# Building the one-hot matrices for the dense gate formation: work split between the vector, scalar and pool engines, and the source of the transposed expert choices

A Trainium2 kernel in raw Bass, reviewed for correctness before it was run.

## The reference

~~~python
import jax, jax.numpy as jnp
from jax import lax
import numpy as np
D_MODEL = 1024
BATCH = 1
SEQ = 128
DEPTH = 2
DEC_BATCH = 1
DEC_SEQ = 512
PAST_LEN = 128
GRID_W = 64
CHUNK = 128
D_MIX = D_MODEL
D_GMLP = D_MIX // 2
D_MLSTM = D_MIX - D_GMLP
H_GMLP = 4
H_MLSTM = 4
DH = D_MLSTM // H_MLSTM
CONV_K = 3
N_KEYS = 128
N_EXPERTS = N_KEYS * N_KEYS
PEER_HEADS = 8
PEER_TOPK = 16
D_KEY = 256
D_HALF = D_KEY // 2
N_GATES = 4 * H_MLSTM
D_IN = 2 * D_GMLP + 4 * D_MLSTM + N_GATES
SPLITS = [D_GMLP, 2 * D_GMLP, 2 * D_GMLP + 2 * D_MLSTM, 2 * D_GMLP + 3 * D_MLSTM, 2 * D_GMLP + 4 * D_MLSTM]
EPS = 1e-6
kernel_name = 'hybrid_gmlp_mlstm_peer_diffusion_step'
def rmsnorm(x, w=None):
    xf = x.astype(jnp.float32)
    y = xf * lax.rsqrt(jnp.mean(xf * xf, axis=-1, keepdims=True) + EPS)
    if w is not None:
        y = y * w.astype(jnp.float32)
    return y.astype(x.dtype)
def modulation(cond, w_mod, b_mod):
    m = jax.nn.silu(cond) @ w_mod + b_mod
    return jnp.split(m[:, None, :], 6, axis=-1)
def conv_ctx(x, w):
    S = x.shape[1]
    xp = jnp.pad(x, ((0, 0), (1, 1), (0, 0)))
    return sum(xp[:, j:j + S] * w[1, j] for j in range(CONV_K))
def conv_grid(x, w):
    B, S, C = x.shape
    rows = S // GRID_W
    xp = jnp.pad(x.reshape(B, rows, GRID_W, C), ((0, 0), (1, 1), (1, 1), (0, 0)))
    y = sum(xp[:, i:i + rows, j:j + GRID_W] * w[i, j] for i in range(CONV_K) for j in range(CONV_K))
    return y.reshape(B, S, C)
def chunk_gmlp(u, v, w_s, b_s):
    B, S, _ = u.shape
    nc = S // CHUNK
    vh = rmsnorm(v.reshape(B, S, H_GMLP, D_GMLP // H_GMLP)).reshape(B, nc, CHUNK, H_GMLP, D_GMLP // H_GMLP)
    mixed = jnp.einsum('hts,bcshd->bcthd', w_s, vh) + b_s.T[:, :, None]
    return u * mixed.reshape(B, S, D_GMLP)
def mlstm_scan(q, k, v, ig, lf, C0, n0, m0):
    B, H, S, _ = q.shape
    nc = S // CHUNK
    def to_chunks(a):
        return jnp.moveaxis(a.reshape(B, H, nc, CHUNK, *a.shape[3:]), 2, 0)
    xs = (to_chunks(q), to_chunks(k), to_chunks(v), to_chunks(ig), to_chunks(lf))
    causal = jnp.tril(jnp.ones((CHUNK, CHUNK), dtype=bool))
    def step(carry, inp):
        C, n, m = carry
        qc, kc, vc, ic, fc = inp
        b = jnp.cumsum(fc, axis=-1)
        dmat = jnp.where(causal, b[..., :, None] - b[..., None, :] + ic[..., None, :], -jnp.inf)
        prior = b + m[..., None]
        m_t = jnp.maximum(prior, jnp.max(dmat, axis=-1))
        w_intra = jnp.exp(dmat - m_t[..., None])
        w_prior = jnp.exp(prior - m_t)
        s = jnp.einsum('bhtd,bhsd->bhts', qc, kc) * w_intra
        num = w_prior[..., None] * jnp.einsum('bhtd,bhde->bhte', qc, C) + jnp.einsum('bhts,bhse->bhte', s, vc)
        den = w_prior * jnp.einsum('bhtd,bhd->bht', qc, n) + jnp.sum(s, axis=-1)
        h = num / jnp.maximum(jnp.abs(den), jnp.exp(-m_t))[..., None]
        bL = b[..., -1]
        log_end = bL[..., None] - b + ic
        m_new = jnp.maximum(bL + m, jnp.max(log_end, axis=-1))
        w_end = jnp.exp(log_end - m_new[..., None])
        decay = jnp.exp(bL + m - m_new)
        C_new = decay[..., None, None] * C + jnp.einsum('bhs,bhsd,bhse->bhde', w_end, kc, vc)
        n_new = decay[..., None] * n + jnp.einsum('bhs,bhsd->bhd', w_end, kc)
        return (C_new, n_new, m_new), h
    init = (C0.astype(jnp.float32), n0.astype(jnp.float32), m0.astype(jnp.float32))
    (C, n, m), hs = lax.scan(step, init, xs)
    return jnp.moveaxis(hs, 0, 2).reshape(B, H, S, DH), C, n, m
def token_mixers(h, conv_fn, C0, n0, m0, w_in, b_gate, conv_w, w_s, b_s, norm_w, w_out):
    B, S, _ = h.shape
    u, vs, qk, v, o, g = jnp.split(h @ w_in, SPLITS, axis=-1)
    y_a = chunk_gmlp(u, vs, w_s, b_s)
    q, k = jnp.split(jax.nn.silu(conv_fn(qk, conv_w)), 2, axis=-1)
    def heads(a):
        return a.reshape(B, S, H_MLSTM, DH).transpose(0, 2, 1, 3).astype(jnp.float32)
    q, k, v = heads(q), heads(k) * (DH ** -0.5), heads(v)
    gates = (g.reshape(B, S, 4, H_MLSTM).astype(jnp.float32) + b_gate.astype(jnp.float32)).transpose(2, 0, 3, 1)
    ig_f, lf_f = gates[0], jax.nn.log_sigmoid(gates[1])
    ig_b, lf_b = gates[2], jax.nn.log_sigmoid(gates[3])
    h_f, Cf, nf, mf = mlstm_scan(q, k, v, ig_f, lf_f, C0[:, 0], n0[:, 0], m0[:, 0])
    rev = lambda a: jnp.flip(a, axis=2)
    h_b, Cb, nb, mb = mlstm_scan(rev(q), rev(k), rev(v), rev(ig_b), rev(lf_b), C0[:, 1], n0[:, 1], m0[:, 1])
    hm = (h_f + rev(h_b)).transpose(0, 2, 1, 3)
    hm = rmsnorm(hm).reshape(B, S, D_MLSTM) * norm_w.astype(jnp.float32)
    y_b = hm.astype(h.dtype) * jax.nn.sigmoid(o)
    out = jnp.concatenate([y_a, y_b], axis=-1) @ w_out
    return out, (jnp.stack([Cf, Cb], axis=1), jnp.stack([nf, nb], axis=1), jnp.stack([mf, mb], axis=1))
def peer(h, w_pq, sub_keys, expert_u, expert_v):
    B, S, D = h.shape
    t = h.reshape(-1, D)
    T = t.shape[0]
    qh = (t @ w_pq).reshape(T, PEER_HEADS, 2, D_HALF).astype(jnp.float32)
    scores = jnp.einsum('thpd,hpkd->thpk', qh, sub_keys.astype(jnp.float32))
    s_top, i_top = lax.top_k(scores, PEER_TOPK)
    cand = s_top[:, :, 0, :, None] + s_top[:, :, 1, None, :]
    cand_idx = i_top[:, :, 0, :, None] * N_KEYS + i_top[:, :, 1, None, :]
    best, pos = lax.top_k(cand.reshape(T, PEER_HEADS, -1), PEER_TOPK)
    idx = jnp.take_along_axis(cand_idx.reshape(T, PEER_HEADS, -1), pos, axis=-1)
    gate = jax.nn.softmax(best, axis=-1).astype(h.dtype)
    def block(args):
        tb, ib, gb = args
        act = jax.nn.gelu(jnp.einsum('td,thkd->thk', tb, expert_u[ib]))
        return jnp.einsum('thk,thkd->td', gb * act, expert_v[ib])
    nb = T // CHUNK
    out = lax.map(block, (t.reshape(nb, CHUNK, D), idx.reshape(nb, CHUNK, PEER_HEADS, PEER_TOPK),
                          gate.reshape(nb, CHUNK, PEER_HEADS, PEER_TOPK)))
    return out.reshape(B, S, D)
def layer(x, mod, conv_fn, C0, n0, m0, w_in, b_gate, conv_w, w_s, b_s, norm_w, w_out,
          peer_wq, peer_keys, peer_u, peer_v):
    sh1, sc1, g1, sh2, sc2, g2 = mod
    hin = rmsnorm(x) * (1 + sc1) + sh1
    mix, state = token_mixers(hin, conv_fn, C0, n0, m0, w_in, b_gate, conv_w, w_s, b_s, norm_w, w_out)
    x = x + g1 * mix
    hin = rmsnorm(x) * (1 + sc2) + sh2
    x = x + g2 * peer(hin, peer_wq, peer_keys, peer_u, peer_v)
    return x, state
def setup_inputs(seed: int = 0) -> dict:
    key = jax.random.key(seed)
    ks = jax.random.split(key, 24)
    nrm = lambda k, shape, s: s * jax.random.normal(k, shape, jnp.float32)
    f_off = jnp.linspace(3.0, 6.0, H_MLSTM)
    z_off = jnp.zeros((H_MLSTM,), jnp.float32)
    gate_off = jnp.stack([z_off, f_off, z_off, f_off])
    return {
        'x_prompt': nrm(ks[0], (BATCH, SEQ, D_MODEL), 1.0),
        'x_sample': nrm(ks[1], (DEC_BATCH, DEC_SEQ, D_MODEL), 1.0),
        'state_C': nrm(ks[2], (DEC_BATCH, DEPTH, 2, H_MLSTM, DH, DH), DH ** -0.5),
        'state_n': nrm(ks[3], (DEC_BATCH, DEPTH, 2, H_MLSTM, DH), 1.0),
        'state_m': nrm(ks[4], (DEC_BATCH, DEPTH, 2, H_MLSTM), 0.5),
        'c': nrm(ks[5], (DEC_BATCH, D_MODEL), 1.0),
        'c_ctx': nrm(ks[6], (D_MODEL,), 1.0),
        'w_mod': nrm(ks[7], (DEPTH, D_MODEL, 6 * D_MODEL), 0.5 * D_MODEL ** -0.5),
        'b_mod': nrm(ks[8], (DEPTH, 6 * D_MODEL), 0.02),
        'w_in': nrm(ks[9], (DEPTH, D_MODEL, D_IN), D_MODEL ** -0.5),
        'b_gate': gate_off[None] + nrm(ks[10], (DEPTH, 4, H_MLSTM), 0.1),
        'conv_w': nrm(ks[11], (DEPTH, CONV_K, CONV_K, 2 * D_MLSTM), 0.3),
        'w_s': nrm(ks[12], (DEPTH, H_GMLP, CHUNK, CHUNK), CHUNK ** -0.5),
        'b_s': 1.0 + nrm(ks[13], (DEPTH, H_GMLP, CHUNK), 0.1),
        'mlstm_norm_w': 1.0 + nrm(ks[14], (DEPTH, D_MLSTM), 0.05),
        'w_out': nrm(ks[15], (DEPTH, D_MIX, D_MODEL), D_MIX ** -0.5),
        'peer_wq': nrm(ks[16], (DEPTH, D_MODEL, PEER_HEADS * D_KEY), D_MODEL ** -0.5),
        'peer_keys': nrm(ks[17], (DEPTH, PEER_HEADS, 2, N_KEYS, D_HALF), D_HALF ** -0.5),
        'peer_u': nrm(ks[18], (DEPTH, N_EXPERTS, D_MODEL), D_MODEL ** -0.5),
        'peer_v': nrm(ks[19], (DEPTH, N_EXPERTS, D_MODEL), 0.5),
        'final_norm_w': 1.0 + nrm(ks[20], (D_MODEL,), 0.05),
    }
def reference(x_prompt, x_sample, state_C, state_n, state_m, c, c_ctx, w_mod, b_mod, w_in, b_gate,
              conv_w, w_s, b_s, mlstm_norm_w, w_out, peer_wq, peer_keys, peer_u, peer_v, final_norm_w):
    B = x_prompt.shape[0]
    zC = jnp.zeros((B, 2, H_MLSTM, DH, DH), jnp.float32)
    zn = jnp.zeros((B, 2, H_MLSTM, DH), jnp.float32)
    zm = jnp.zeros((B, 2, H_MLSTM), jnp.float32)
    xp, xs = x_prompt, x_sample
    new_C, new_n, new_m = [], [], []
    for l in range(DEPTH):
        params = (w_in[l], b_gate[l], conv_w[l], w_s[l], b_s[l], mlstm_norm_w[l], w_out[l],
                  peer_wq[l], peer_keys[l], peer_u[l], peer_v[l])
        mod_ctx = modulation(c_ctx[None], w_mod[l], b_mod[l])
        mod_lat = modulation(c, w_mod[l], b_mod[l])
        xp, (Cl, nl, ml) = layer(xp, mod_ctx, conv_ctx, zC, zn, zm, *params)
        xs, _ = layer(xs, mod_lat, conv_grid, state_C[:, l], state_n[:, l], state_m[:, l], *params)
        new_C.append(Cl)
        new_n.append(nl)
        new_m.append(ml)
    y_prompt = rmsnorm(xp, final_norm_w)
    y_sample = rmsnorm(xs, final_norm_w)
    new_state_C = jnp.stack(new_C, axis=1).astype(x_prompt.dtype)
    new_state_n = jnp.stack(new_n, axis=1).astype(x_prompt.dtype)
    new_state_m = jnp.stack(new_m, axis=1).astype(x_prompt.dtype)
    return (y_prompt, y_sample, new_state_C, new_state_n, new_state_m)
_drawn_inputs = setup_inputs
def setup_inputs(seed=0):
    import zlib
    import numpy as np
    out = dict(_drawn_inputs(seed))
    spreads = {}
    factors = {'state_C': 4.438, 'state_n': 4.2, 'state_m': 6.365, 'mlstm_norm_w': 4.339}
    for name, (base, spread) in spreads.items():
        noise = np.random.default_rng([zlib.crc32(name.encode()), seed]).standard_normal(out[name].shape)
        drawn = base * np.exp(spread * noise) if base else spread * noise
        out[name] = __import__('jax').numpy.asarray(drawn.astype(out[name].dtype))
    for name, factor in factors.items():
        out[name] = (out[name] * factor).astype(out[name].dtype)
    return out
~~~

## The kernel before

This version passed the check below.

Parts that the change does not touch are left out, as marked.

~~~python
from contextlib import ExitStack
import concourse.bass as bass
from concourse import mybir
F32 = mybir.dt.float32
U32 = mybir.dt.uint32
ALU = mybir.AluOpType
ACT = mybir.ActivationFunctionType
AX = mybir.AxisListType
P = 128
D = 1024
KD = D // P
SAMPLE_TILES = 4
TILES = SAMPLE_TILES + 1
CTX = TILES - 1
T = TILES * P
NS = SAMPLE_TILES * P
DEPTH = 2
GRID_W = 64
HEADS = 4
DH = 128
R = 2 * HEADS
ROWS = 64
D_G = 512
D_IN = 2 * D_G + 4 * D_G + 4 * HEADS
N_KEYS = 128
N_EXPERTS = N_KEYS * N_KEYS
PH = 8
TOPK = 16
EPS = 1e-6
LOWEST = -3.0e38
DENSE = 3
ND = DENSE * P
GATHERED = (3, 4)
XB, XA = 32, 16
X0 = XB + XA
NX = ND - X0
PARTS, SHARES = P // XB, P // XA
MOVED = 2 * P - X0
USLOTS, VSLOTS = 8, 8
OCT = 8
BLOCKS = 6
KEPT = NX // BLOCKS
GW = NX - KEPT
BY_BLOCK = KEPT // OCT
FIRST_AT, NEXT_AT = 0, 24
SLOTS = 80
HIDDEN = TOPK - P // SHARES
BUNITS = P // PARTS // TOPK
ROUNDS = (0, 1, 1 + BUNITS, 1 + BUNITS + PH, 1 + BUNITS + 2 * PH)
UNITS = ROUNDS[-1]
STEADY, BY_STEP = 18, 4
HOTS = 3
BY_SCALAR = (4, 5, 4, 5)
BY_POOL = (2, 2, 2, 1)
HEAVY = (30, 32, 34, 36)
def up_to(n, share):
    return sum(share[m % 4] for m in range(n))
BY_VECTOR = [2 + OCT - BY_SCALAR[m] - BY_POOL[m] for m in range(4)]
def gathered_done(j):
    begun = HIDDEN + BY_STEP * max(0, min(j, STEADY) - 1)
    steps = range(STEADY, N_KEYS - 1)
    load = lambda s: 2 if s - NEXT_AT in HEAVY else 5
    return begun + (2 * UNITS * TOPK - HIDDEN - BY_STEP * (STEADY - 1)) * sum(load(s) for s in steps if s < j) // sum(load(s) for s in steps)
def rows_before(u, k):
    return u * TOPK + k - HIDDEN
def gathered_op(q):
    p, r = (q + TOPK) // (2 * TOPK), (q + TOPK) % (2 * TOPK)
    if p == 0:
        return "dot", 0, r - TOPK
    if p == UNITS:
        return "add", UNITS - 1, r
    if r == 0 or (r % 2 and r < 2 * TOPK - 1):
        return "dot", p, (r + 1) // 2
    return "add", p - 1, (r - 1) // 2
VA = DH + 1
class Lane:
    def __init__(self, eng, own):
        self.eng, self.own, self.sent, self.settled = eng, own, {}, {}
    def do(self, ins, sem=None):
# ... lines 80 to 88 left out
def build(nc, io):
    ctx = ExitStack()
    cleared, made = [], {}
    def sb(name, shape, dt=F32):
        return ctx.enter_context(nc.sbuf_tensor(name, shape, dt))
    def sem(name):
        if name not in made:
            made[name] = ctx.enter_context(nc.semaphore(name))
            cleared.append(made[name])
        return made[name]
    with ctx:
# ... lines 100 to 124 left out
        spare = sb("spare", [P, 2])
        iota_k = sb("iota_k", [P, N_KEYS])
        gate_rows = nc.dram_tensor("gate_rows", (2 * DEPTH, 2 * D), F32, kind="Internal").ap()
        gate_dram = nc.dram_tensor("expert_gates", (N_KEYS // 2, P, 2 * GW), F32, kind="Internal").ap()
        late_rows = nc.dram_tensor("late_rows", (2, P, D), F32, kind="Internal").ap()
        ctx_scores = nc.dram_tensor("context_scores", (P, 2 * D), F32, kind="Internal").ap()
        part_sums = nc.dram_tensor("part_sums", (2, P, D), F32, kind="Internal").ap()
        share_idx = nc.dram_tensor("share_experts", (XA, P), U32, kind="Internal").ap()
        share_gate = nc.dram_tensor("share_gates", (XA, P), F32, kind="Internal").ap()
        minus_m = nc.dram_tensor("minus_m_rows", (DEPTH * R, T), F32, kind="Internal").ap()
        part_rows = nc.dram_tensor("part_rows", (X0, D), F32, kind="Internal").ap()
# ... lines 136 to 138 left out
        ps = ctx.enter_context(nc.psum_tensor("ps", [P, 8, 512], F32))
# ... lines 140 to 179 left out
        gate_b = carve(kn_area, 0, 2, D)
        keys_t = carve(kn_area, 0, 2 * PH, N_KEYS)
        def rows(i):
            return gates_area[0:ROWS, i * T:(i + 1) * T]
# ... lines 184 to 189 left out
        NB_ = len(GATHERED)
# ... lines 191 to 200 left out
        eq_a = y_nat[:, 0:3, :]
        gate_s = [carve(big, 5120 + n * N_KEYS * KEPT, N_KEYS, KEPT) for n in range(2)]
        hot1 = carve(big, 21504, HOTS, OCT, P)
        hot2 = carve(big, 21504 + HOTS * OCT * P, HOTS, OCT, P)
        choice_t = carve(gates_area, 4 * T, 2, 3 * P)
        sc_b = carve(big, 27648, 2, 2 * PH, P)
        sc_4 = h_t[:, :, ND:T]
# ... lines 208 to 244 left out
        NB = DEPTH * 6
        NQ = D // 4
# ... lines 247 to 249 left out
        s_gu = [ctx.enter_context(nc.semaphore(f"u_row_{k}")) for k in range(USLOTS)]
        s_gv = [ctx.enter_context(nc.semaphore(f"v_row_{k}")) for k in range(VSLOTS)]
        TAIL = GATHERED + (2, 1, 0)
        for l in range(DEPTH):
            L = slice(l, l + 1)
# ... lines 255 to 336 left out
            JO = [0, 4, 1, 5, 2, 6, 3, 7]
            UO = (0, 3, 1, 2, CTX)
            NQK = 3 if first else 4
            U_DONE = (1, 2, 4, 6, 7)
            NPROJ = 4 * TILES
# ... lines 342 to 347 left out
            def mix_sync(sp):
# ... lines 349 to 366 left out
                sp.dma_start(bst[:, :], of("b_st", "a p h -> p (a h)")).then_inc(s_load, 16)
                sp.dma_start(normw, of("mlstm_norm_w", "a n -> a n").broadcast_to([P, D_G])).then_inc(s_load, 16)
                if first:
                    for j in range(3, 10):
# ... lines 371 to 385 left out
                sp.dma_start(gate1_b.rearrange("p c d -> p (c d)"),
                             gate_rows[2 * l:2 * l + 1].broadcast_to([P, 2 * D])).then_inc(s_grl, 16)
                sp.wait_ge(s_sc, HEADS)
                sp.wait_ge(s_kt, TILES)
# ... lines 390 to 415 left out
            def mix_tensor(pe):
# ... lines 417 to 476 left out
                pe.wait_ge(s_w[0], 16)
                for n, j in enumerate(JO):
                    if n == 1:
                        pe.wait_ge(s_gb, 3)
# ... lines 481 to 514 left out
                if first:
                    pe.wait_ge(s_gr, 2 * DEPTH)
                for q, row in enumerate((g_a, g_wp, g_em, g_we)):
                    for c in range(TILES):
                        n = (q * TILES + c) * ROWS
                        pe.transpose(ps[:, 4 + n // 512, n % 512:n % 512 + ROWS], row[:, c * P:(c + 1) * P], ident[0:ROWS, 0:ROWS])
                for r in range(R):
                    row = 32 * (r // HEADS) + r % HEADS
                    last = pe.matmul(ps[:, 7, r * TILES:(r + 1) * TILES], ident[0:ROWS, row:row + 1].broadcast_to([ROWS, P]),
                                     small[:, 2, :], start=True, stop=True)
                last.then_inc(s_ct, 1)
# ... lines 526 to 639 left out
            def mix_scalar(act):
# ... lines 641 to 704 left out
                act.dma_start(p_w.rearrange("p r t -> p (r t)"),
                              minus_m[R * l:R * (l + 1), :].rearrange("(o r) t -> o (r t)", o=1).broadcast_to([P, R * T])).then_inc(s_nm, 16)
                if first:
                    mod_rows(10)
# ... lines 709 to 793 left out
            def mix_pool(pool):
# ... lines 795 to 819 left out
                for n in range(R):
                    h, d = n // 2, n % 2
                    pool.wait_ge(s_e1, n + 1)
                    v = p_w[:, d * HEADS + h, :].rearrange("p (c t) -> p c t", t=P)
                    pool.tensor_tensor(v, v, cap[:, d:d + 1, :].broadcast_to([P, TILES, P]), ALU.add).then_inc(s_e2, 1)
                pool.wait_ge(s_pe, TILES)
                pool.wait_ge(s_cc, 1)
                pool.wait_ge(s_kn, 1)
                if first:
                    pool.wait_ge(s_grow, 16 * 2 * DEPTH)
                for n, c in enumerate(UO):
                    if n >= 2:
                        pool.wait_ge(s_u, n - 1)
                    pool.tensor_tensor(both(wv[n % 2]), v_a[:, c, :, :].unsqueeze(2).broadcast_to([P, HEADS, 2, VA]),
                                       cols[:, 3, c, :].rearrange("p (d h) -> p h d", d=2).unsqueeze(3).broadcast_to([P, HEADS, 2, VA]),
                                       ALU.mult).then_inc(s_wv, 1)
                pool.wait_ge(s_load, 16 * 5)
# ... lines 837 to 839 left out
            def mix_vector(dve):
                lane = Lane(dve, own)
                def mod_columns(j):
                    ll, m = j // 6, j % 6
                    dve.wait_ge(s_mcol, j + 1)
                    for n in range(2):
                        last = dve.scalar_tensor_tensor(
                            out=mod_t[:, ll, 8 * m:8 * m + 8, :].rearrange("p (q s) c -> p s q c", s=2)[:, n],
                            in0=ps[:, 7, n * P:(n + 1) * P].rearrange("p (q c) -> p q c", q=4)[:, :, 0:2],
                            scalar=1.0 if m in (1, 4) else 0.0,
                            in1=bmod_t[:, ll, 8 * m:8 * m + 8].rearrange("p (q s) -> p s q", s=2)[:, n].unsqueeze(2).broadcast_to([P, 4, 2]),
                            op0=ALU.add, op1=ALU.add)
                    last.then_inc(s_mod, 1)
# ... lines 853 to 954 left out
                by_c = lambda row: row.rearrange("p (c t) -> p c t", t=P)
                spread = lambda q: small[:, q, :].unsqueeze(2).broadcast_to([ROWS, TILES, P])
                lane.do(dve.tensor_scalar(g_nm, g_m, -1.0, None, ALU.mult))
                lane.do(dve.tensor_tensor(by_c(g_wp), by_c(g_m), spread(0), ALU.subtract))
# ... lines 959 to 978 left out
                for h in range(HEADS):
                    for d in range(2):
# ... lines 981 to 983 left out
                        v = p_w[:, r, :].rearrange("p (c t) -> p c t", t=P)
                        dve.tensor_tensor(v, v, cols[:, 0, :, r:r + 1].broadcast_to([P, TILES, P]), ALU.add).then_inc(s_e1, 1)
                    dve.wait_ge(s_sc, h + 1)
                    for d in range(2):
# ... lines 988 to 1000 left out
                lane.settle()
                lane.do(dve.tensor_tensor(v20, v20, rs2.unsqueeze(2).broadcast_to([P, 20, DH]), ALU.mult), s_vh)
                dve.wait_ge(s_pe, 3 * TILES)
                for h in range(HEADS):
# ... lines 1005 to 1038 left out
                def heads(t, x):
# ... lines 1040 to 1056 left out
                    lane.do(dve.tensor_tensor(h4[:, :, :, 0:DH], h4[:, :, :, 0:DH],
                                              den[:, 1, :].rearrange("p (h d) -> p h d", d=2).unsqueeze(3).broadcast_to([P, 2, 2, DH]), ALU.mult))
                    lane.settle()
                    lane.do(dve.tensor_tensor(hm[:, 2 * x * DH:(2 * x + 2) * DH].rearrange("p (h e) -> p h e", e=DH),
# ... lines 1061 to 1133 left out
            s_rk = sem("choices_ready")
            s_ft = sem("choices_transposed")
            s_ce = sem("choices_copied")
            s_oh = sem("vector_one_hots")
            s_am = sem("scaled_one_hots")
            s_oh2 = sem("pool_one_hots")
            s_f = sem("gates_formed")
            s_fe = sem("gates_evacuated")
            s_gst = [sem(f"gates_stored_{n}") for n in range(2)]
# ... lines 1143 to 1157 left out
            NG = len(GATHERED)
            G0 = GATHERED[0]
            SKIPPED = X0 // OCT
            GROUPS = DENSE * (P // OCT) - SKIPPED
            UNIT = [(i, t, u - ROUNDS[i]) for i, t in enumerate((CTX, G0, CTX, G0)) for u in range(ROUNDS[i], ROUNDS[i + 1])]
# ... lines 1163 to 1166 left out
            def stream(sp, j, par):
                e = bass.ds(l * N_KEYS + j, 1)
                return (lambda: sp.dma_start(u_s[par], io["peer_ut"][e].rearrange("a p (k e) -> p (a k) e", e=P)).then_inc(s_us[par], 16),
                        lambda: sp.dma_start(v_s[par], io["peer_v"].rearrange("(e p) d -> e p d", p=P)[e].rearrange("a p d -> p (a d)")).then_inc(s_vs[par], 16))
            with nc.Block() as block:
                @block.sync
                def _(sp):
# ... lines 1174 to 1191 left out
                    for t in range(XA):
                        sp.dma_start(y_nat[SHARES * t:SHARES * (t + 1), CTX, :],
                                     part_rows[XB + t:XB + t + 1, :].broadcast_to([SHARES, D])).then_inc(s_qr, 16)
                    for part in range(PARTS):
                        sp.dma_start(y_nat[XB * part:XB * (part + 1), G0, :], part_rows[0:XB, :]).then_inc(s_qr, 16)
                    sp.wait_ge(s_s, 4 * PH)
                    sp.dma_start(gate_b.rearrange("p c d -> p (c d)"),
                                 gate_rows[2 * l + 1:2 * l + 2].broadcast_to([P, 2 * D])).then_inc(s_grl, 16)
                    sp.wait_ge(s_sbe, 2 * PH)
                    sp.dma_start(ctx_scores.rearrange("p (g k) -> p g k", k=P), sc_b[:, 1, :, :]).then_inc(s_qs, 16)
# ... lines 1202 to 1225 left out
                    scores_of(2, 0, 1)
                    with sp.Fori(0, N_KEYS // 4 - 1) as m:
                        for n in range(4):
                            scores_of(3 + 4 * m + n, 1 - n % 2, 2 + 4 * m + n)
                            if n % 2 == 0:
                                gates_of(2 + 2 * m + n // 2, n // 2)
                            values_of(2 + 4 * m + n, n % 2, 1 + 4 * m + n)
                    scores_of(N_KEYS - 1, 1, N_KEYS - 2)
                    values_of(N_KEYS - 2, 0, N_KEYS - 3)
                    values_of(N_KEYS - 1, 1, N_KEYS - 2)
                    if not final:
                        next_weights(sp, l + 1)
                        sp.wait_ge(s_wg, (8 if first else 4) * 16)
                    else:
                        sp.dma_start(fw, io["final_norm_w"].broadcast_to([P, D])).then_inc(s_in, 16)
                        for n, t in enumerate(TAIL):
                            sp.wait_ge(s_xn, normed + n + 1)
                            dst = io["y_prompt"][0] if t == CTX else io["y_sample"][0, t * P:(t + 1) * P, :]
# ... lines 1244 to 1246 left out
                def _(pe):
# ... lines 1248 to 1296 left out
                        if g >= 1:
                            f = g - 1
                            pe.wait_ge(s_qe, 2 * PH + f + 1)
                            if f >= 2:
                                pe.wait_ge(s_sbe, f - 1)
                            for t in range(NG):
                                last = pe.matmul(ps[:, 6 + f % 2, t * P:(t + 1) * P], q_r[:, f % 2, t * P:(t + 1) * P],
                                                 keys_t[:, f, :], start=True, stop=True)
                            last.then_inc(s_s, 1)
                    pe.wait_ge(s_top, PH)
                    pe.wait_ge(s_sbe, 2 * PH)
                    def choices(i):
                        for q, src in enumerate((exp_i1, exp_i2, exp_gate)):
                            last = pe.transpose(ps[:, 6 + i % 2, q * P:(q + 1) * P], src[:, i, :], ident[:, :])
                        last.then_inc(s_ft, 1)
                    pe.wait_ge(s_rk, 1)
                    choices(0)
                    for n in range(GROUPS):
                        i, g = (n + SKIPPED) // 16, (n + SKIPPED) % 16
                        if g == 8 and i + 1 < DENSE:
                            choices(i + 1)
                        pe.wait_ge(s_oh, up_to(n + 1, BY_VECTOR))
                        pe.wait_ge(s_am, up_to(n + 1, BY_SCALAR))
                        pe.wait_ge(s_oh2, up_to(n + 1, BY_POOL))
                        if n >= 2:
                            pe.wait_ge(s_fe, n - 1)
                        for tt in range(OCT):
                            last = pe.matmul(pair(n % 2)[:, tt * P:(tt + 1) * P], hot2[:, n % HOTS, tt, :], hot1[:, n % HOTS, tt, :],
                                             start=True, stop=True)
                        last.then_inc(s_f, 1)
                    def scores(par, u_count, free):
                        pe.wait_ge(s_us[par], u_count)
                        if free is not None:
                            pe.wait_ge(s_ge, free)
                        for k in range(KD):
                            last = pe.matmul(ps[:, 6 + par, 0:NX], u_s[par][:, k, :], h_t[:, k, X0:ND], start=(k == 0), stop=(k == KD - 1))
                        last.then_inc(s_a, 1)
                    def products(par, v_count, ready, first=False, last_step=False):
                        pe.wait_ge(s_vs[par], v_count)
                        pe.wait_ge(s_h, ready)
                        for n in range(2):
                            last = pe.matmul(ps[:, 4 + n, :], h_s[par][:, MOVED:NX], v_s[par][:, n * 512:(n + 1) * 512],
                                             start=first, stop=False, skip_group_check=True)
                        if last_step:
                            last.then_inc(s_fin, 1)
# ... lines 1342 to 1351 left out
                    products(0, 16, 1, first=True)
                    with pe.Fori(0, N_KEYS // 2 - 1) as m:
                        scores(0, 16 * (m + 2), 2 * m + 1)
                        products(1, 16 * (m + 1), 2 * m + 2)
                        scores(1, 16 * (m + 2), 2 * m + 2)
                        products(0, 16 * (m + 2), 2 * m + 3)
                    products(1, 16 * (N_KEYS // 2), N_KEYS, last_step=True)
                    pe.wait_ge(s_qr, 16 * (XA + PARTS + 4))
                    for n in range(2):
# ... lines 1361 to 1371 left out
                def _(act):
# ... lines 1373 to 1393 left out
                            act.wait_ge(s_s, 2 * PH + g)
                            act.activation(sc_b[:, :, g - 1, :], ps[:, 6 + (g - 1) % 2, 0:NG * P].rearrange("p (t k) -> p t k", k=P), ACT.Copy).then_inc(s_sbe, 1)
                    act.wait_ge(s_sbe, 2 * PH)
                    act.activation(sc_4, sc_b[:, 0, :, :].rearrange("p (k a) b -> p k (a b)", a=2), ACT.Copy).then_inc(s_sbe, 1)
                    act.wait_ge(s_b7, 1)
                    act.activation(exp_gate[:, 0:DENSE, :], gate_xa, ACT.Exp).then_inc(s_e7, 1)
                    def choices(i):
                        act.wait_ge(s_ft, i + 1)
                        act.activation(choice_t[:, i % 2, :], ps[:, 6 + i % 2, 0:3 * P], ACT.Copy).then_inc(s_ce, 1)
                    def evacuate(n):
                        b, g = n // BY_BLOCK, n % BY_BLOCK
                        if b >= 2:
                            act.wait_ge(s_gst[b % 2], 16 * (b // 2))
                        act.wait_ge(s_f, n + 1)
                        act.activation(gate_s[b % 2][:, :, OCT * g:OCT * (g + 1)], pair(n % 2).rearrange("p (t j) -> p j t", j=P),
                                       ACT.Copy).then_inc(s_fe, 1)
                    choices(0)
                    for n in range(GROUPS):
                        i, g = (n + SKIPPED) // 16, (n + SKIPPED) % 16
                        if g == 10 and i + 1 < DENSE:
                            choices(i + 1)
                        act.wait_ge(s_oh, up_to(n, BY_VECTOR) + 1)
                        for tt in range(BY_SCALAR[n % 4]):
                            t = 2 * P + OCT * g + tt
                            act.activation(hot1[:, n % HOTS, tt, :], hot1[:, n % HOTS, tt, :], ACT.Identity,
                                           scale=choice_t[:, i % 2, t:t + 1]).then_inc(s_am, 1)
                        if n >= 1:
                            evacuate(n - 1)
                    evacuate(GROUPS - 1)
                    act.wait_ge(s_fe, GROUPS)
                    def gelu(j, par):
                        act.wait_ge(s_a, j + 1)
                        if j >= 2:
                            act.wait_ge(s_h, j - 1)
                        act.activation(gelu_s[par], ps[:, 6 + par, 0:NX], ACT.Gelu_apprx_tanh).then_inc(s_ge, 1)
                    for j in range(N_KEYS):
                        gelu(j, j % 2)
                        if j == FIRST_AT + 7:
                            act.wait_ge(s_tv, 2 * PH)
                            act.dma_start(sc_4, ctx_scores.rearrange("p (k n) -> p k n", k=KD)).then_inc(s_csl, 16)
                        if j == FIRST_AT + 11:
                            act.wait_ge(s_b7, 2)
                            act.activation(exp_gate[:, G0:G0 + 1, :], gate_x4, ACT.Exp).then_inc(s_e7, 1)
# ... lines 1437 to 1476 left out
                def _(dve):
# ... lines 1478 to 1515 left out
                    def ranks_of_slots(pos, row, col, rowf, colf):
                        tail, wide = pos.bitcast(F32), row.bitcast(F32)
                        lane.settle()
                        lane.do(dve.tensor_scalar(row, pos, 3, None, ALU.logical_shift_right))
# ... lines 1520 to 1523 left out
                        lane.settle()
                        lane.do(dve.scalar_tensor_tensor(out=tail, in0=rowf, scalar=9.0, in1=colf, op0=ALU.is_equal, op1=ALU.mult))
                        lane.do(dve.tensor_scalar(wide, rowf, 1.0, 8.0, ALU.is_equal, ALU.mult))
                        lane.settle()
                        lane.do(dve.tensor_scalar(rowf, rowf, -1.0, 0.0, ALU.add, ALU.max))
                        lane.do(dve.tensor_tensor(colf, colf, tail, ALU.subtract))
                        lane.settle()
                        lane.do(dve.tensor_tensor(rowf, rowf, tail, ALU.add))
                        lane.do(dve.tensor_tensor(colf, colf, wide, ALU.add))
                        lane.settle()
                    def compare(u, eq, ranks):
                        s, half, x = u // 4, u // 2 % 2, u % 2
                        lane.do(dve.tensor_tensor(by_ranks(eq[:, u % 3, :]),
                                                  ranks[x][:, s, half * 64:half * 64 + 64].unsqueeze(2).broadcast_to([P, 64, TOPK]),
                                                  iota16[:, :].unsqueeze(1).broadcast_to([P, 64, TOPK]), ALU.is_equal), s_eq)
                    def resolve(u, count, t0, eq):
                        s, half, x = u // 4, u // 2 % 2, u % 2
# ... lines 1541 to 1545 left out
                    def shift(t0, t1, gate_x):
                        v = by_head(exp_gate[:, t0:t1, :])
                        lane.do(dve.tensor_tensor(by_head(gate_x), v, v[:, :, 0:1].broadcast_to([P, (t1 - t0) * PH, TOPK]), ALU.subtract), s_b7)
                    def softmax(t0, t1, count):
                        v = by_head(exp_gate[:, t0:t1, :])
# ... lines 1551 to 1555 left out
                        lane.settle()
                        lane.do(dve.tensor_tensor(v, v, sm.unsqueeze(2).broadcast_to([P, (t1 - t0) * PH, TOPK]), ALU.mult))
                        lane.settle()
                    def expert_rows(tile, flat):
                        lane.do(dve.scalar_tensor_tensor(out=flat, in0=exp_i1[:, tile, :], scalar=float(N_KEYS), in1=exp_i2[:, tile, :],
                                                         op0=ALU.mult, op1=ALU.add))
                        lane.settle()
# ... lines 1563 to 1599 left out
                    def keys_of_slots(rank, x, keys, eq, dst, h0, h1):
                        v = keys.rearrange("p t (h x) a -> p (t h) x a", x=2)
                        n = (h1 - h0) * TOPK
                        for a in range(TOPK):
                            lane.do(dve.scalar_tensor_tensor(
                                out=eq[:, 0:n * TOPK].rearrange("p (h k a) -> p h k a", k=TOPK, a=TOPK)[:, :, :, a],
                                in0=rank[:, 0, h0 * TOPK:h1 * TOPK].rearrange("p (h k) -> p h k", k=TOPK), scalar=float(a),
                                in1=v[:, h0:h1, x, a:a + 1].broadcast_to([P, h1 - h0, TOPK]), op0=ALU.is_equal, op1=ALU.mult))
                        lane.settle()
                        lane.do(dve.tensor_reduce(dst[:, h0 * TOPK:h1 * TOPK], eq[:, 0:n * TOPK].rearrange("p (s a) -> p s a", a=TOPK),
                                                  AX.X, ALU.add))
                        lane.settle()
                    def first_half(h, top, index, src, dst):
                        first_max(h, top, src)
                        cut_first(h, top, src, dst)
                        first_index(h, top, index, src)
                    def second_half(h, top, index, dst):
                        second_max(h, top, dst)
                        dve.engine_nop().then_inc(s_tv, 1)
                        second_index(h, top, index, dst)
                    src_4 = lambda h: (lambda x, t: sc_4[:, h, x * P:(x + 1) * P])
                    dst_4 = lambda x, t: cut_4[:, x, :]
                    dve.wait_ge(s_s, 4 * PH)
                    for n in range(GROUPS):
                        i, g = (n + SKIPPED) // 16, (n + SKIPPED) % 16
                        if n == 0 or g == 0:
                            dve.wait_ge(s_ce, i + 1)
                        if n >= HOTS:
                            dve.wait_ge(s_f, n + 1 - HOTS)
                        some = BY_SCALAR[n % 4]
                        dve.tensor_tensor(hot1[:, n % HOTS, 0:some, :], iota_k[:, :].unsqueeze(1).broadcast_to([P, some, N_KEYS]),
                                          choice_t[:, i % 2, OCT * g:OCT * g + some].unsqueeze(2).broadcast_to([P, some, N_KEYS]),
                                          ALU.is_equal).then_inc(s_oh, 1)
                        dve.tensor_tensor(hot2[:, n % HOTS, :, :], iota_k[:, :].unsqueeze(1).broadcast_to([P, OCT, N_KEYS]),
                                          choice_t[:, i % 2, P + OCT * g:P + OCT * (g + 1)].unsqueeze(2).broadcast_to([P, OCT, N_KEYS]),
                                          ALU.is_equal).then_inc(s_oh, 1)
                        for tt in range(some, OCT - BY_POOL[n % 4]):
                            t = OCT * g + tt
                            dve.tensor_scalar(hot1[:, n % HOTS, tt, :], iota_k[:, :], choice_t[:, i % 2, t:t + 1],
                                              choice_t[:, i % 2, 2 * P + t:2 * P + t + 1], ALU.is_equal, ALU.mult).then_inc(s_oh, 1)
                    def weigh(j, par, past):
                        by_block = lambda v: v[:, 0:GW].rearrange("p (b t) -> p b t", t=KEPT)
                        dve.wait_ge(s_ge, j + 1)
                        dve.wait_ge(s_gs[j // 2 % 2], 16 * (j // 4 + 1))
                        if past is not None:
                            dve.wait_ge(s_g2, past)
                        dve.tensor_tensor(by_block(h_s[par]), by_block(gelu_s[par]),
                                          g_s[j // 2 % 2].rearrange("p (b s t) -> p b s t", s=2, t=KEPT)[:, :, par, :], ALU.mult)
                        dve.tensor_tensor(h_s[par][:, GW:NX], gelu_s[par][:, GW:NX], gate_s[1][:, j, :], ALU.mult).then_inc(s_h, 1)
                    dve.wait_ge(s_sbe, 2 * PH + 1)
                    dve.wait_ge(s_f, GROUPS)
                    dve.wait_ge(s_qd, 16 * (2 * PARTS + 2))
                    for h in range(2):
                        first_half(h, top_4, index_4, src_4(h), dst_4)
                        second_half(h, top_4, index_4, dst_4)
                    def dot(u, k):
                        tile, at = UNIT[u][1], k % USLOTS
                        dve.wait_ge(s_gu[at], 16 * landed(u, k, USLOTS))
                        dve.tensor_tensor_reduce(out=u_ring[at], in0=u_ring[at], in1=y_nat[:, tile, :],
                                                 scale=1.0, scalar=0.0, op0=ALU.mult, op1=ALU.add,
                                                 accum_out=act_c[:, k:k + 1]).then_inc(s_dot, 1)
# ... lines 1661 to 1765 left out
                    dve.wait_ge(s_grl, 32)
                    for j in range(N_KEYS):
                        weigh(j, j % 2, j - 1 if j >= 2 else None)
                        choose_first(j - FIRST_AT)
# ... lines 1770 to 1782 left out
                    dve.tensor_tensor(y_turned[:, 4:8, X0:2 * P].rearrange("p (b n) t -> p b n t", n=2),
                                      ps[:, 2:4, 0:2 * MOVED].rearrange("p b (n t) -> p b n t", t=MOVED),
                                      mod[:, 44:48, 0:1].rearrange("p (b n) c -> p b n c", n=2).broadcast_to([P, 2, 2, MOVED]),
                                      ALU.mult).then_inc(s_yc, 1)
                    for n in range(NG):
# ... lines 1788 to 1797 left out
                def _(pool):
                    mix_pool(pool)
                    def pairs(h, top, cand):
                        n = cand.shape[1]
                        one, two = top[:, :, 2 * h, :], top[:, :, 2 * h + 1, :]
                        pool.tensor_tensor(cand[:, :, h, 0:16], one[:, :, 0:1].broadcast_to([P, n, 16]), two, ALU.add).then_inc(s_cd, 1)
                        pool.tensor_tensor(cand[:, :, h, 16:72].rearrange("p t (a b) -> p t a b", b=8),
                                           one[:, :, 1:8].unsqueeze(3).broadcast_to([P, n, 7, 8]),
                                           two[:, :, 0:8].unsqueeze(2).broadcast_to([P, n, 7, 8]), ALU.add).then_inc(s_cd, 1)
                        pool.tensor_tensor(cand[:, :, h, 72:80], one[:, :, 8:16], two[:, :, 0:1].broadcast_to([P, n, 8]), ALU.add).then_inc(s_cd, 1)
                    def keys_of_ranks(u, count, eq, top_if):
                        s, half, x = u // 4, u // 2 % 2, u % 2
                        pool.wait_ge(s_eq, count)
                        v = eq[:, u % 3, :].rearrange("p (h a b) -> p h a b", h=4, b=TOPK)
                        key = top_if[:, s, 8 * half + x:8 * half + 8:2, :]
                        pool.tensor_tensor(v, v, key.unsqueeze(2).broadcast_to([P, 4, TOPK, TOPK]), ALU.mult).then_inc(s_pm, 1)
                    for h in range(PH):
                        pool.wait_ge(s_tv, h + 1)
                        pairs(h, top_va, cand_a)
                    for u in range(4 * DENSE):
                        keys_of_ranks(u, u + 1, eq_a, top_ifa)
                    pool.wait_ge(s_s, 4 * PH)
                    for n in range(GROUPS):
                        i, g = (n + SKIPPED) // 16, (n + SKIPPED) % 16
                        if n == 0 or g == 0:
                            pool.wait_ge(s_ce, i + 1)
                        if n >= HOTS:
                            pool.wait_ge(s_f, n + 1 - HOTS)
                        for tt in range(OCT - BY_POOL[n % 4], OCT):
                            t = OCT * g + tt
                            pool.tensor_scalar(hot1[:, n % HOTS, tt, :], iota_k[:, :], choice_t[:, i % 2, t:t + 1],
                                               choice_t[:, i % 2, 2 * P + t:2 * P + t + 1], ALU.is_equal, ALU.mult).then_inc(s_oh2, 1)
                    def rows_at(u, k):
                        i, tile, h = UNIT[u]
                        if i == 0:
                            return a_idx[:, k - HIDDEN:k - HIDDEN + 1]
                        at = slice(h * TOPK + k, h * TOPK + k + 1)
                        return part_idx[:, 0, at] if i == 1 else exp_idx[:, GATHERED[i - 2], at]
                    def u_row(n):
                        u, k = (n + HIDDEN) // TOPK, (n + HIDDEN) % TOPK
                        if n >= USLOTS:
                            pool.wait_ge(s_dot, n - USLOTS + 1)
                        pool.indirect_dma_start(
                            out=u_ring[k % USLOTS], out_offset=None, in_=io["peer_u"][:, :],
                            in_offset=bass.IndirectOffsetOnAxis(ap=rows_at(u, k), axis=0),
                        ).then_inc(s_gu[k % USLOTS], 16)
                    def v_row(n):
                        u, k = (n + HIDDEN) // TOPK, (n + HIDDEN) % TOPK
                        if n >= VSLOTS:
                            past = n - VSLOTS
                            pool.wait_ge(s_ax, UNIT[(past + HIDDEN) // TOPK][0] + 1 + past + 1)
                        pool.indirect_dma_start(
                            out=v_ring[:, k % VSLOTS, :], out_offset=None, in_=io["peer_v"][:, :],
# ... lines 1851 to 1856 left out
                    pool.wait_ge(s_sbe, 2 * PH + 1)
                    pool.wait_ge(s_f, GROUPS)
                    for q in range(HIDDEN, 2 * TOPK * UNITS):
                        kind, u, k = gathered_op(q)
# ... lines 1861 to 1896 left out
def kernel(**inputs):
# ... lines 1898 to 1911 left out
    arrays = {
# ... lines 1913 to 1921 left out
        "w_out": a["w_out"], "peer_wq": a["peer_wq"],
        "keys_t": a["peer_keys"].reshape(DEPTH, 2 * PH, N_KEYS, DH).transpose(0, 3, 1, 2),
        "peer_u": a["peer_u"].reshape(DEPTH * N_EXPERTS, D), "peer_v": a["peer_v"].reshape(DEPTH * N_EXPERTS, D),
        "peer_ut": a["peer_u"].reshape(DEPTH * N_KEYS, N_KEYS, KD, P).transpose(0, 3, 2, 1).reshape(DEPTH * N_KEYS, P, D),
        "final_norm_w": a["final_norm_w"].reshape(1, D),
    }
# ... lines 1928 to 1933 left out
    io = {k: nc.dram_tensor(f"in_{k}", v.shape, mybir.dt.from_np(v.dtype), kind="ExternalInput").ap() for k, v in arrays.items()}
    io.update({k: nc.dram_tensor(f"out_{k}", s, F32, kind="ExternalOutput").ap() for k, s in outs.items()})
# ... lines 1936 to 1941 left out
~~~

## The change

For each group of eight tokens, the vector engine now builds both whole one-hot tensors with two wide `is_equal` instructions. It reads the transposed expert indices directly from the PSUM bank the tensor engine wrote, so it no longer waits for the copy to SBUF. The scalar engine multiplies the first three or four rows of `hot1` by their gates, and the pool engine multiplies the rest with one broadcast `tensor_tensor`. This replaces many small vector and pool `tensor_scalar` instructions and simplifies the semaphore counts to `2 * n + 2` and `n + 1`.

~~~diff
--- before.py
+++ after.py
@@ -49,14 +49,12 @@
 ROUNDS = (0, 1, 1 + BUNITS, 1 + BUNITS + PH, 1 + BUNITS + 2 * PH)
 UNITS = ROUNDS[-1]
 STEADY, BY_STEP = 18, 4
 HOTS = 3
-BY_SCALAR = (4, 5, 4, 5)
-BY_POOL = (2, 2, 2, 1)
+BY_SCALAR = (4, 3, 4, 3)
 HEAVY = (30, 32, 34, 36)
 def up_to(n, share):
     return sum(share[m % 4] for m in range(n))
-BY_VECTOR = [2 + OCT - BY_SCALAR[m] - BY_POOL[m] for m in range(4)]
 def gathered_done(j):
     begun = HIDDEN + BY_STEP * max(0, min(j, STEADY) - 1)
     steps = range(STEADY, N_KEYS - 1)
     load = lambda s: 2 if s - NEXT_AT in HEAVY else 5
@@ -1314,11 +1312,11 @@
                     for n in range(GROUPS):
                         i, g = (n + SKIPPED) // 16, (n + SKIPPED) % 16
                         if g == 8 and i + 1 < DENSE:
                             choices(i + 1)
-                        pe.wait_ge(s_oh, up_to(n + 1, BY_VECTOR))
+                        pe.wait_ge(s_oh, 2 * n + 2)
                         pe.wait_ge(s_am, up_to(n + 1, BY_SCALAR))
-                        pe.wait_ge(s_oh2, up_to(n + 1, BY_POOL))
+                        pe.wait_ge(s_oh2, n + 1)
                         if n >= 2:
                             pe.wait_ge(s_fe, n - 1)
                         for tt in range(OCT):
                             last = pe.matmul(pair(n % 2)[:, tt * P:(tt + 1) * P], hot2[:, n % HOTS, tt, :], hot1[:, n % HOTS, tt, :],
@@ -1411,9 +1409,9 @@
                     for n in range(GROUPS):
                         i, g = (n + SKIPPED) // 16, (n + SKIPPED) % 16
                         if g == 10 and i + 1 < DENSE:
                             choices(i + 1)
-                        act.wait_ge(s_oh, up_to(n, BY_VECTOR) + 1)
+                        act.wait_ge(s_oh, 2 * n + 1)
                         for tt in range(BY_SCALAR[n % 4]):
                             t = 2 * P + OCT * g + tt
                             act.activation(hot1[:, n % HOTS, tt, :], hot1[:, n % HOTS, tt, :], ACT.Identity,
                                            scale=choice_t[:, i % 2, t:t + 1]).then_inc(s_am, 1)
@@ -1622,22 +1620,16 @@
                     dve.wait_ge(s_s, 4 * PH)
                     for n in range(GROUPS):
                         i, g = (n + SKIPPED) // 16, (n + SKIPPED) % 16
                         if n == 0 or g == 0:
-                            dve.wait_ge(s_ce, i + 1)
+                            dve.wait_ge(s_ft, i + 1)
                         if n >= HOTS:
                             dve.wait_ge(s_f, n + 1 - HOTS)
-                        some = BY_SCALAR[n % 4]
-                        dve.tensor_tensor(hot1[:, n % HOTS, 0:some, :], iota_k[:, :].unsqueeze(1).broadcast_to([P, some, N_KEYS]),
-                                          choice_t[:, i % 2, OCT * g:OCT * g + some].unsqueeze(2).broadcast_to([P, some, N_KEYS]),
-                                          ALU.is_equal).then_inc(s_oh, 1)
-                        dve.tensor_tensor(hot2[:, n % HOTS, :, :], iota_k[:, :].unsqueeze(1).broadcast_to([P, OCT, N_KEYS]),
-                                          choice_t[:, i % 2, P + OCT * g:P + OCT * (g + 1)].unsqueeze(2).broadcast_to([P, OCT, N_KEYS]),
-                                          ALU.is_equal).then_inc(s_oh, 1)
-                        for tt in range(some, OCT - BY_POOL[n % 4]):
-                            t = OCT * g + tt
-                            dve.tensor_scalar(hot1[:, n % HOTS, tt, :], iota_k[:, :], choice_t[:, i % 2, t:t + 1],
-                                              choice_t[:, i % 2, 2 * P + t:2 * P + t + 1], ALU.is_equal, ALU.mult).then_inc(s_oh, 1)
+                        wide = [P, OCT, N_KEYS]
+                        for q, hot in enumerate((hot1, hot2)):
+                            dve.tensor_tensor(hot[:, n % HOTS, :, :], iota_k[:, :].unsqueeze(1).broadcast_to(wide),
+                                              ps[:, 6 + i % 2, q * P + OCT * g:q * P + OCT * (g + 1)].unsqueeze(2).broadcast_to(wide),
+                                              ALU.is_equal).then_inc(s_oh, 1)
                     def weigh(j, par, past):
                         by_block = lambda v: v[:, 0:GW].rearrange("p (b t) -> p b t", t=KEPT)
                         dve.wait_ge(s_ge, j + 1)
                         dve.wait_ge(s_gs[j // 2 % 2], 16 * (j // 4 + 1))
@@ -1820,14 +1812,13 @@
                     for n in range(GROUPS):
                         i, g = (n + SKIPPED) // 16, (n + SKIPPED) % 16
                         if n == 0 or g == 0:
                             pool.wait_ge(s_ce, i + 1)
-                        if n >= HOTS:
-                            pool.wait_ge(s_f, n + 1 - HOTS)
-                        for tt in range(OCT - BY_POOL[n % 4], OCT):
-                            t = OCT * g + tt
-                            pool.tensor_scalar(hot1[:, n % HOTS, tt, :], iota_k[:, :], choice_t[:, i % 2, t:t + 1],
-                                               choice_t[:, i % 2, 2 * P + t:2 * P + t + 1], ALU.is_equal, ALU.mult).then_inc(s_oh2, 1)
+                        some = BY_SCALAR[n % 4]
+                        rest = hot1[:, n % HOTS, some:OCT, :]
+                        pool.wait_ge(s_oh, 2 * n + 1)
+                        pool.tensor_tensor(rest, rest, choice_t[:, i % 2, 2 * P + OCT * g + some:2 * P + OCT * (g + 1)].unsqueeze(2)
+                                           .broadcast_to([P, OCT - some, N_KEYS]), ALU.mult).then_inc(s_oh2, 1)
                     def rows_at(u, k):
                         i, tile, h = UNIT[u]
                         if i == 0:
                             return a_idx[:, k - HIDDEN:k - HIDDEN + 1]
~~~

## The check

The check is the build for the chip, then a run in the instruction-level simulator with its race detector on. The run must end, and the outputs must be finite and agree with the reference within bounds. The ways it can end:

A. it passes
B. a data race: two accesses to the same memory (SBUF, PSUM or DRAM) that nothing orders, a PSUM bank conflict among them
C. a semaphore race: a wait that different increments can meet, or an increment or clear that is not ordered with a wait and can change what the wait sees
D. deadlock or hang: instructions wait on each other for ever, whether the build finds the cycle, the simulator stops, or the run times out
E. NaN or inf turns up in an output or on the way
F. wrong values: finite, but they differ from the reference by more than the check allows
G. a read of memory that was never written or still holds another tile's data, or an access out of bounds
H. the build refuses the kernel: no space, an operand or instruction that the hardware rules do not allow, or a check of the builder such as low-precision accumulation
I. the chip stops the program with an error

## The review, before the run

With `X0 = 48`, `SKIPPED` is 6 and `GROUPS` is 42. Tile 0 covers n = 0..9, tile 1 covers n = 10..25 and tile 2 covers n = 26..41.

**Counts.** The vector engine adds two to `s_oh` per group, `hot1` first. So `2 * n + 1` means `hot1` of group n is written, and `2 * n + 2` means both are. The scalar engine adds `BY_SCALAR[n % 4]` to `s_am`, and the tensor engine waits for `up_to(n + 1, BY_SCALAR)`. The pool engine adds one to `s_oh2`, matched by `n + 1`. Each semaphore has one incrementing engine, and no cyclic wait is visible.

**`hot1`/`hot2` slots.** The vector engine waits `s_f >= n + 1 - HOTS` before reusing a slot. That implies the tensor engine consumed group n-3 after the scalar and pool engines had scaled it. The pool engine's dropped `s_f` wait is covered by its new `s_oh` wait. Scalar rows `0:some` and pool rows `some:OCT` are disjoint. Safe.

**PSUM reuse.** `choices(2)` rewrites bank 6 at n = 18. By then the tensor engine has passed `s_oh >= 36`, so the vector reads of tile 0 have finished. The scalar copy is covered through `s_oh2`, because the pool engine waits on `s_ce`. The last group's waits order these reads before any later tensor-engine write to the banks. Safe.

**Shapes and rules.** `ps[:, 6 + i % 2, q * P + OCT * g:...]` picks `exp_i1` and `exp_i2` in transpose order. Each vector instruction has one PSUM input. The pool engine touches only SBUF. The gate slice has `OCT - some` columns, matching `rest`. Values and numerics are unchanged.

**`choice_t` on the scalar engine (least trusted).** The scalar engine writes it in `choices(0)`:

`act.activation(choice_t[:, i % 2, :], ps[...], ACT.Copy).then_inc(s_ce, 1)`

It then reads it as `scale=choice_t[:, i % 2, t:t + 1]`. Between them stands only `act.wait_ge(s_oh, 2 * n + 1)`.

Before the change that wait was enough. The vector engine had waited `s_ce >= i + 1` before its first increment, so `s_oh >= 1` proved the copy had landed. Now the vector engine waits `s_ft >= i + 1`, which the tensor engine raises before the copy starts. At n = 0, `s_oh >= 1` says nothing about `s_ce`.

The first proof to come back is by way of the pool engine's `s_ce` wait, `s_oh2`, the tensor engine and `s_f`. The scalar engine meets it only in `evacuate(0)`, after the scaling of n = 1. The seven scalings of groups 0 and 1 (4 + 3) therefore have no semaphore path from the copy.

Program order is not an adequate edge here. This kernel waits on its own engine's semaphore elsewhere for the same reason: `act.wait_ge(s_sbe, 2 * PH)` precedes the scalar read of `sc_b`, and `lane.settle()` stands between dependent vector instructions. The Trainium skill's page "VectorE: DVE Perf Modes" reports same-engine reads of a fresh per-partition operand returning stale data, including a ScalarE accumulator result used as the next `scale`. At likely durations the copy (384 columns) ends before the 1024-element compare, so values would probably be right. A detector that follows ordering would still report the pair.

For tile 1 the copy is at n = 4 and its first use at n = 10. Later `s_am` increments order it only if scalar completions are taken as in order. Tile 2 is alike.

**Bank sharing.** After `s_ft >= 1` the scalar copy and the vector compare both read bank 6, on all partitions, with no order between them. The Trainium skill's page "PSUM — Partial Sum Buffer" counts read against read by two engines in one bank and quadrant as a collision. Tile 0 is the exposed case, since both start on the same increment. This is a second route to the same class of failure.

Adding `act.wait_ge(s_ce, i + 1)` before the scalings would close the `choice_t` hole. Having the vector engine wait for `s_ce` would close both, at the cost of the overlap.

Chances: A 0.13, B 0.79, C 0.02, D 0.02, E 0.005, F 0.015, G 0.005, H 0.01, I 0.005.

Forecast: B

## The result

The version failed with a data race.

~~~text
PsumBankConflict: PSUM bank conflict (core 0): Activation READ(ps) and the earlier DVE READ(ps) both use PSUM bank 6, partitions 0-31, and nothing orders them: the earlier instruction is DVE instruction #889 and engine Activation is only synchronized with DVE instructions through #883. Two engines may not access one 2048-byte PSUM bank within the same 32-partition quadrant at the same time, reads included and whether or not their bytes overlap (here partitions 0-127 on DVE and 0-127 on Activation): the bank is one single-ported RAM per partition and the hardware does not arbitrate. On trn2 the NEFF runs to completion and NRT reports TRAINIUM_NC_ERROR_TYPE_PSUM_COLLISION (NRT_EXEC_COMPLETED_WITH_ERR, code 1004), a colliding read can return corrupted data and a colliding Activation or DVE write is mostly dropped; measured for every pairing of a PE write, an Activation read or write and a DVE read or write in one block, clean across quadrants and across banks. Order the two with a semaphore wait, or put them on different banks. (neuron-cc's scheduler fences such pairs, in a pass concourse does not run; Tile serializes the accesses to each PSUM bank.)
Prior Instruction I-5357 : DVE TensorTensor out=[dt.float32@big_set+26624:[[32000, 128], [1, 1024]]] in=[dt.float32@iota_k_set:[[128, 128], [0, 8], [1, 128]], dt.float32@ps_set+3264:[[4096, 128], [1, 8], [0, 128]]] op=AluOpType.is_equal  update:S[vector_one_hots]++1
Current Instruction I-3261 : ACT Activation wait:S[choices_transposed]>=1 out=[dt.float32@gates_area_set+2560:[[4480, 128], [1, 384]]] in=[dt.float32@ps_set+3072:[[4096, 128], [1, 384]], 0, 1, 0] func=ActivationFunctionType.Copy  update:S[choices_copied]++1
~~~

## The repair

A later version passed the same check. Against the failing version:

~~~diff
--- before.py
+++ after.py
@@ -1615,19 +1615,19 @@
                         second_max(h, top, dst)
                         dve.engine_nop().then_inc(s_tv, 1)
                         second_index(h, top, index, dst)
                     src_4 = lambda h: (lambda x, t: sc_4[:, h, x * P:(x + 1) * P])
                     dst_4 = lambda x, t: cut_4[:, x, :]
                     dve.wait_ge(s_s, 4 * PH)
                     for n in range(GROUPS):
                         i, g = (n + SKIPPED) // 16, (n + SKIPPED) % 16
                         if n == 0 or g == 0:
-                            dve.wait_ge(s_ft, i + 1)
+                            dve.wait_ge(s_ce, i + 1)
                         if n >= HOTS:
                             dve.wait_ge(s_f, n + 1 - HOTS)
                         wide = [P, OCT, N_KEYS]
                         for q, hot in enumerate((hot1, hot2)):
                             dve.tensor_tensor(hot[:, n % HOTS, :, :], iota_k[:, :].unsqueeze(1).broadcast_to(wide),
                                               ps[:, 6 + i % 2, q * P + OCT * g:q * P + OCT * (g + 1)].unsqueeze(2).broadcast_to(wide),
                                               ALU.is_equal).then_inc(s_oh, 1)
                     def weigh(j, par, past):
                         by_block = lambda v: v[:, 0:GW].rearrange("p (b t) -> p b t", t=KEPT)
~~~

## Why

**The fault.** The change moved the vector engine's index operand from the SBUF copy `choice_t` to the PSUM bank holding the transposes. It also replaced `dve.wait_ge(s_ce, i + 1)` with `dve.wait_ge(s_ft, i + 1)`. The scalar engine's `choices(i)` reads the same bank after the same wait, `act.wait_ge(s_ft, i + 1)`. One tensor-engine increment therefore releases two readers of one bank, and in tile 0's first three trips nothing orders them.

**Decoding the message.** The scalar instruction waits `S[choices_transposed]>=1`, so i = 0. It reads `ps_set+3072`, which is 6 * 512, the start of bank 6. It writes `gates_area_set+2560`, which is 4 * 640, slot 0 of `choice_t`. This is `choices(0)`.

The vector instruction reads `ps_set+3264`, which is 192 elements into bank 6. With `q * P + OCT * g` that gives q = 1 and g = 8, so it is the `hot2` compare. `hot2` begins at 21504 + 3072 = 24576. The output at 26624 is 2048 further on, which is slot 2. Tile 0 has n = g - 6 = 2, and 2 % 3 = 2 fits. Tile 2 with g = 8 would be n = 34, whose slot is 1. The instruction is therefore the second compare of trip n = 2.

**How far the hole reaches.** Trips 0, 1 and 2 skip the `s_f` wait because `HOTS` is 3. Their six compares have no wait that depends on the copy. Trip 3 waits for `s_f >= 1`. The tensor engine's group 0 needs `s_oh2 >= 1`, and the pool engine reaches that only after `s_ce >= 1`. So the copy precedes trip 3. The tool names the last of the six compares. "Only synchronized with DVE instructions through #883" agrees with #884 to #889 being those six, if they are numbered consecutively.

Tiles 1 and 2 are better covered. The vector engine enters tile 1 at n = 10 after `s_f >= 8`. That requires scalar scalings of group 7, which stand after the copy issued at n = 4. Tile 2 starts at n = 26 after `s_f >= 24`, and its copy is at n = 20. Both arguments rely on scalar instructions completing in order.

**The repair.** The only changed line puts `dve.wait_ge(s_ce, i + 1)` back. `s_ce` is incremented by the copy itself on completion, so every vector compare of a tile follows the scalar read of that tile's transposes. This cures the conflict and does not merely quiet the checker. The price is the overlap that the earlier wait bought.

The same line also orders `choice_t` for the scalar engine. Its wait `s_oh >= 2 * n + 1` again implies that the tile's copy has landed.

The new `BY_SCALAR`, the pool multiply, the wide compares, the PSUM operands and the recounted `s_oh` and `s_oh2` waits all stay in the passing version. None of them fails the check once that wait is back; the PSUM operands conflict with the copy only under the earlier wait.

**Not settled.** The tool stopped at the copy, which precedes the scalings in scalar program order. No run shows whether the `choice_t` read would have been reported alone. Adding only `act.wait_ge(s_ce, i + 1)` before the scalings (not run) would leave the two readers of bank 6 unordered.

## On a chip

Yes, where the two reads overlap, which is likely because one increment releases both. By the Trainium skill's page "PSUM — Partial Sum Buffer", a ScalarE read against a VectorE read of one bank and quadrant was measured to raise `PSUM_COLLISION` with status 1004 and mostly to return wrong data. Here that could corrupt the expert indices in the one-hots or the gates in `choice_t`. No chip run of this kernel is shown.

## The review in hindsight

The forecast of B was right, and the review named the pair that the tool reported: after `s_ft >= 1` "the scalar copy and the vector compare both read bank 6, on all partitions, with no order between them", with tile 0 as the exposed case. The step that found this pair was seeing that "both start on the same increment". Following what `s_oh >= 1` proved before and after the change found the `choice_t` hole, which no run tested alone.

The ranking was off. The review gave the least trust to `choice_t` on the scalar engine and called the bank a "second route". In scalar program order the copy comes before any scaling, so a conflict at the copy is met first. The bank hazard was also the better supported one, since it needs no argument about same-engine completion.

The review did not count the exposed compares either. The guard `if n >= HOTS:` gives three trips, which is six reads.

It did say that having the vector engine wait for `s_ce` would close both holes, and the passing version does exactly that.

## What to carry to other kernels

When an operand moves from an SBUF copy to the PSUM bank that was copied, list every engine that touches the bank, and order readers against readers too. Two engines released by the same producer increment are unordered unless some wait, direct or through other engines, puts one after the other. When a wait moves to an earlier semaphore, check what other engines had been inferring through the old one. Count the first trips separately, because slot-reuse waits that order later trips are skipped there.
